# A change to a kernel

A Trainium2 kernel in raw Bass. Each change is traced through the code before it is run; then its result is given, and at the end why.

## The inputs

From the reference program:

~~~python
D_MODEL = 1024
BATCH = 1
SEQ = 1024
DEPTH = 2
DEC_BATCH = 8
DEC_SEQ = 8
PAST_LEN = 1024
PAGE_SIZE = 128
N_A_LAYERS = DEPTH // 2
N_B_LAYERS = DEPTH - N_A_LAYERS
N_HEADS = 16
HEAD_DIM = D_MODEL // N_HEADS
CONV_WIDTH = 3
D_FF = -(-8 * D_MODEL // (3 * 256)) * 256
PLE_DIM = 256
Q_BLOCK = 128
EPS = 1e-6
FORGET_BIAS_INIT = 3.0
kernel_name = "yoco_shortconv_forgetting_attn_step"
_drawn_inputs = setup_inputs
def setup_inputs(seed: int = 0) -> dict:
    key = jax.random.key(seed)
    ks = jax.random.split(key, 28)
    n_pages = PAST_LEN // PAGE_SIZE
    n_used = DEC_BATCH * n_pages
    n_pool = n_used + n_used // 4
    def nrm(k, shape, scale):
        return jax.random.normal(k, shape, jnp.float32) * scale
    return {
        'x_prompt': nrm(ks[0], (BATCH, SEQ, D_MODEL), 1.0),
        'x_sample': nrm(ks[1], (DEC_BATCH, DEC_SEQ, D_MODEL), 1.0),
        'state_conv': nrm(ks[2], (N_A_LAYERS, DEC_BATCH, CONV_WIDTH - 1, D_MODEL), 1.0),
        'cache_k': nrm(ks[3], (n_pool, PAGE_SIZE, N_HEADS, HEAD_DIM), 1.0),
        'cache_v': nrm(ks[4], (n_pool, PAGE_SIZE, N_HEADS, HEAD_DIM), 1.0),
        'cache_logf': jax.nn.log_sigmoid(FORGET_BIAS_INIT + nrm(ks[5], (n_pool, PAGE_SIZE, N_HEADS), 1.0)),
        'page_table': jax.random.permutation(ks[6], n_pool)[:n_used].reshape(DEC_BATCH, n_pages).astype(jnp.int32),
        'p_prompt': nrm(ks[7], (DEPTH, BATCH, SEQ, PLE_DIM), 1.0),
        'p_sample': nrm(ks[8], (DEPTH, DEC_BATCH, DEC_SEQ, PLE_DIM), 1.0),
        'norm_g': 1.0 + nrm(ks[9], (DEPTH, 4, D_MODEL), 0.02),
        'w_in': nrm(ks[10], (N_A_LAYERS, D_MODEL, 3 * D_MODEL), D_MODEL ** -0.5),
        'w_conv': nrm(ks[11], (N_A_LAYERS, CONV_WIDTH, D_MODEL), CONV_WIDTH ** -0.5),
        'w_out': nrm(ks[12], (N_A_LAYERS, D_MODEL, D_MODEL), D_MODEL ** -0.5),
        'g_kv': 1.0 + nrm(ks[13], (D_MODEL,), 0.02),
        'w_k': nrm(ks[14], (D_MODEL, D_MODEL), D_MODEL ** -0.5),
        'w_v': nrm(ks[15], (D_MODEL, D_MODEL), D_MODEL ** -0.5),
        'w_f': nrm(ks[16], (D_MODEL, N_HEADS), D_MODEL ** -0.5),
        'b_f': FORGET_BIAS_INIT + nrm(ks[17], (N_HEADS,), 0.1),
        'w_q': nrm(ks[18], (N_B_LAYERS, D_MODEL, D_MODEL), D_MODEL ** -0.5),
        'w_o': nrm(ks[19], (N_B_LAYERS, D_MODEL, D_MODEL), D_MODEL ** -0.5),
        'w_gate': nrm(ks[20], (DEPTH, D_MODEL, D_FF), D_MODEL ** -0.5),
        'w_up': nrm(ks[21], (DEPTH, D_MODEL, D_FF), D_MODEL ** -0.5),
        'w_down': nrm(ks[22], (DEPTH, D_FF, D_MODEL), D_FF ** -0.5),
        'w_ple': nrm(ks[23], (DEPTH, PLE_DIM, D_MODEL), PLE_DIM ** -0.5),
        'w_ple_gate': nrm(ks[24], (DEPTH, D_MODEL, D_MODEL), D_MODEL ** -0.5),
    }
def setup_inputs(seed=0):
    import zlib
    import numpy as np
    out = dict(_drawn_inputs(seed))
    spreads = {}
    factors = {'g_kv': 2.74}
    for name, (base, spread) in spreads.items():
        noise = np.random.default_rng([zlib.crc32(name.encode()), seed]).standard_normal(out[name].shape)
        drawn = base * np.exp(spread * noise) if base else spread * noise
        out[name] = __import__('jax').numpy.asarray(drawn.astype(out[name].dtype))
    for name, factor in factors.items():
        out[name] = (out[name] * factor).astype(out[name].dtype)
    return out
~~~

## The kernel

This version passes the check below. Parts that the changes do not touch are left out, as marked.

~~~python
from contextlib import ExitStack
import concourse.bass as bass
from concourse import mybir
F32 = mybir.dt.float32
F32R = mybir.dt.float32r
I32 = mybir.dt.int32
ALU = mybir.AluOpType
ACT = mybir.ActivationFunctionType
AX_X = mybir.AxisListType.X
ds = bass.ds
P = 128
D = 1024
C = D // P
SEQ = 1024
NB, NQ = 8, 8
NS = NB * NQ
T = SEQ + NS
# ... lines 18 to 24 left out
TILES = [(0, 384), (384, 384), (768, T - 768)]
NT = len(TILES)
# ... lines 27 to 31 left out
SLAB0, BLK0 = {}, {}
_s = _b = 0
for _name, _ns, _nb in STAGES:
    SLAB0[_name], BLK0[_name] = _s, _b
    _s, _b = _s + _ns, _b + _nb
SLABS, BLKS = _s, _b
RAWS = 3
HLS = 2
ACCS = 2 * NT
# ... lines 41 to 43 left out
XS0 = {"in": 0, "ffn0": 3, "pg0": 6, "kvq": 9, "o": 12, "ffn1": 15, "pg1": 18}
# ... lines 45 to 47 left out
JOINT = {"out": 0, "o": 1}
ROW_G, ROW_KV, ROW_CONV, ROW_STATE, NVEC = 0, 8, 9, 12, 28
REG = C * T * 4
B0 = 16640
A_H, A_XH, A_XL, A_Y, A_G = (B0 + i * REG for i in range(5))
A_RAW = B0 + 5 * REG
A_WH = A_RAW + RAWS * 4096
A_STG = A_WH + HLS * 4096
A_RB = A_STG + 8192
A_MISC = A_RB + 4352
def trunk(nc, ins, outs):
# ... lines 59 to 65 left out
    def sb(name, shape, dt, off):
        return nc.alloc_sbuf_tensor_at(name, shape, dt, offset=off)
    h = sb("h", [P, C, T], F32, A_H)
    xs_hi = sb("xs_hi", [P, C, T], F32R, A_XH)
    xs_lo = sb("xs_lo", [P, C, T], F32R, A_XL)
# ... lines 71 to 74 left out
    raw = [sb(f"raw{i}", [P, 1024], F32, A_RAW + 4096 * i) for i in range(RAWS)]
    w_hi = [sb(f"w_hi{i}", [P, 1024], F32R, A_WH + 4096 * i) for i in range(HLS)]
    w_lo = [sb(f"w_lo{i}", [P, 1024], F32R, A_RAW + 4096 * i) for i in range(RAWS)]
    bgate = sb("bgate", [P, C, T], F32, A_Y)
    mix_hi = sb("mix_hi", [P, C, T], F32R, A_Y)
    zconv = sb("zconv", [P, C, T], F32, A_G)
    mix_lo = sb("mix_lo", [P, C, T], F32R, A_G)
# ... lines 82 to 89 left out
    rbB = sb("rbB", [P, T], F32, A_RB)
# ... lines 91 to 95 left out
    hsq = [sb(f"hsq{i}", [P, 4, 384], F32, A_G + 17408 + 6144 * i) for i in range(2)]
    hs = [sb(f"hs{i}", [P, 384], F32, A_G + 29696 + 1536 * i) for i in range(NT)]
    p_nat = sb("p_nat", [P, NTB, PLE], F32, A_G + 17408)
    pT_hi = sb("pT_hi", [P, 2, T], F32R, A_G)
    pT_lo = sb("pT_lo", [P, 2, T], F32R, A_G + 8704)
# ... lines 101 to 106 stand in the diff
    rows_out = [sb(f"rows_out{i}", [P, D], F32, A_STG + 4096 * i) for i in range(2)]
# ... lines 108 to 179 left out
    with ExitStack() as ctx:
        psum = ctx.enter_context(nc.psum_tensor("psum", [P, 8, 512], F32))
        def sem(name):
            return ctx.enter_context(nc.semaphore(name))
        def acc(b, t):
            return psum[:, 3 * (b % 2) + t, 0:TILES[t][1]]
        raw_landed = [sem(f"raw_landed{i}") for i in range(RAWS)]
        hi_ready = sem("hi_ready")
        lo_ready = sem("lo_ready")
        slab_used = sem("slab_used")
        acc_ready = sem("acc_ready")
        acc_free = sem("acc_free")
# ... lines 192 to 203 left out
        xs_hi_ready, xs_ready = sem("xs_hi_ready"), sem("xs_ready")
        tile_squared, tile_summed = sem("tile_squared"), sem("tile_summed")
        tok_sum, tok_std = sem("tok_sum"), sem("tok_std")
        tok_ready, row_ready = sem("tok_ready"), sem("row_ready")
        y_scaled, row_kept = sem("y_scaled"), sem("row_kept")
# ... lines 209 to 215 stand in the diff
        conv_tr, conv_rows_done, conv_stored = sem("conv_tr"), sem("conv_rows_done"), sem("conv_stored")
# ... lines 217 to 222 left out
        ple_added = sem("ple_added")
# ... lines 224 to 283 left out
        def ready(blk, t, two=False, second=0):
            return blk * NT + (2 * t + second + 1 if two else second * NT + t + 1)
# ... lines 286 to 299 left out
        def _(sp):
            def cols(w, c0, n=P, k=C):
# ... lines 302 to 308 stand in the diff
                sp.dma_start(raw[slot][:, :].rearrange("p (k n) -> p k n", k=k), src)\
                    .then_inc(raw_landed[slot], 16)
            def plain(name, w, skip=0, take=C):
                for m in range(skip, take):
                    load(SLAB0[name] + m, cols(w, m * P), C, P)
# ... lines 314 to 388 left out
        def _(pool):
# ... lines 390 to 410 left out
            pool.wait_ge(conv_rows_done, 2)
# ... lines 412 to 439 stand in the diff
                pool.wait_ge(acc_ready, NT * (BLK0[f"pp{layer}"] - C))
                for tb, (t0, n) in enumerate(TOKB):
# ... lines 442 to 448 stand in the diff
                    pool.wait_ge(tr_act, tr0 + tb + 1)
# ... lines 450 to 453 left out
            pool.wait_ge(acc_free, ACCS + NT * (BLK0["k"] + 8))
# ... lines 455 to 544 left out
            pool.wait_ge(pt_ready, HEADG * H)
# ... lines 546 to 552 stand in the diff
            pool.wait_ge(rows_stored[1], 16 * NTB)
            pool.wait_ge(conv_stored, 32)
            pool.wait_ge(f_stored, 32)
# ... lines 556 to 566 stand in the diff
                if gain is None:
                    A(out[:, :], src[:, :], ACT.Copy).then_inc(hi_ready, 1)
                else:
# ... lines 570 to 572 left out
                    ins.then_inc(hi_ready, 1)
            def hi_run(n, count, gain=None):
                for j in range(n, n + count):
                    hi(j, gain)
            def block_squares(name, src, m, done, count):
                act_e.wait_ge(done, count)
                p = PQ[name]
                if m >= 3:
                    act_e.wait_ge(psq_added, 7 * p + m - 2)
                dst = SSUM[name] if m == 0 else PSQ[name][m % 2]
                A(dst[:, :], src[:, m, :], ACT.Square).then_inc(psq_ready, 1)
            def norm(name, seq, xs0, raw_split=False):
                s0, pending = STEP0[name], None
                for k, (kind, t) in enumerate(seq):
# ... lines 587 to 604 left out
                    if kind == "pre":
                        def pending(s=s, t=t, t0=t0, n=n):
                            act_e.wait_ge(rb_used, s + 1)
                            A(xs_hi[:, :, t0:t0 + n], xn[t % 2][:, :, 0:n], ACT.Copy).then_inc(xs_hi_ready, 1)
                    elif raw_split:
                        def pending(t=t, t0=t0, n=n):
                            act_e.wait_ge(h_ready, HR0[name] + t + 1)
                            A(xs_hi[:, :, t0:t0 + n], h[:, :, t0:t0 + n], ACT.Copy).then_inc(xs_hi_ready, 1)
                if pending is not None:
                    pending()
            def joint(name, y_, squares, post_row, pre_row, ffn_slab):
# ... lines 616 to 622 stand in the diff
                    A(dst[:, t0:t0 + n], acc(b0 + m, t), ACT.Square).then_inc(tile_squared, 1)
                    A(y_[:, m, t0:t0 + n], acc(b0 + m, t), ACT.Copy, scale=vecT[:, m, post_row:post_row + 1])\
                        .then_inc(acc_free, 1)
                def high(t, half):
                    t0, n = TILES[t]
                    act_e.wait_ge(h_dve, 6 * b + 2 * t + half + 1)
                    for c in range(4 * half, 4 * half + 4):
                        ins = A(xs_hi[:, c, t0:t0 + n], h[:, c, t0:t0 + n], ACT.Copy,
                                scale=vecT[:, c, pre_row:pre_row + 1])
                    ins.then_inc((xs_half, xs_hi_ready)[half], 1)
                def h_squares(t, half):
                    t0, n = TILES[t]
# ... lines 635 to 670 stand in the diff
                A(tok_dev[:, c:c + NT], psum[:, 6, c:c + NT], ACT.Sqrt, bias=eps_c[:, :], scale=1.0 / D)\
                    .then_inc(tok_std, 1)
            def keep_row(q):
                t0, n = TILES[q % 6 - NT]
                act_e.wait_ge(row_ready, q + 1)
                A(rbB[:, t0:t0 + n], psum[:, 7, 0:n], ACT.Copy).then_inc(row_kept, 1)
# ... lines 677 to 694 left out
            A(vecT[:, :, :].rearrange("p c n -> p (c n)"), psum[:, 6, 0:C * NVEC], ACT.Copy).then_inc(vec_done, 1)
# ... lines 696 to 698 left out
            with act_e.Fori(0, C // 2) as i:
                for u in range(2):
                    for j in range(3):
                        hi(3 * u + j + 1, None, i, 6)
# ... lines 703 to 708 stand in the diff
                    .then_inc(conv_rows_done, 1)
            act_e.wait_ge(conv_stored, 32)
            joint("out", y_mix, psq, ROW_G + 1, ROW_G + 2, SLAB0["ffn0"])
            def ffn(layer):
                name = f"ffn{layer}"
                n0, b0 = SLAB0[name], BLK0[name]
                def gate_up(n, blk, chunk, par, i=None, first=False):
                    for j in range(2):
                        two = first and j == 0
# ... lines 718 to 731 stand in the diff
                            A(hid_hi[par][:, j, t0:t0 + nn], act[:, t0:t0 + nn], ACT.Copy)\
# ... lines 733 to 748 left out
            def ple(layer):
# ... lines 750 to 761 left out
                def split_hi(t):
                    t0, n = TILES[t]
                    act_e.wait_ge(ple_added, NT * (C - 1) + t + 1)
                    A(xs_hi[:, :, t0:t0 + n], h[:, :, t0:t0 + n], ACT.Copy).then_inc(xs_hi_ready, 1)
                for m in range(C):
# ... lines 767 to 772 stand in the diff
                        if q >= NT:
                            act_e.wait_ge(ple_added, q + 1 - NT)
# ... lines 775 to 781 stand in the diff
                    block_squares("n_kv", h, C - 1, ple_added, NT * C)
# ... lines 783 to 909 left out
        def _(dve):
# ... lines 911 to 913 left out
            def lo(n, gain=None, i=None, per=0):
                part_hi, part = w_hi[n % HLS], raw[n % RAWS]
                out = w_lo[n % RAWS]
                dve.wait_ge(hi_ready, n + 1 if i is None else i * per + (n + 1))
                if gain is None:
                    V.tensor_tensor(out[:, :], part[:, :], part_hi[:, :].bitcast(F32), ALU.subtract).then_inc(lo_ready, 1)
                else:
                    for c in range(C):
                        k = slice(c * P, (c + 1) * P)
                        ins = V.scalar_tensor_tensor(out[:, k], part[:, k], vecT[:, c, gain:gain + 1],
                                                     part_hi[:, k].bitcast(F32), ALU.mult, ALU.subtract)
                    ins.then_inc(lo_ready, 1)
# ... lines 926 to 928 left out
            def tile_ready(blk, t, last=False, two=False, second=0):
                dve.wait_ge(acc_ready, ready(blk, t, two, second))
                if last:
                    dve.sem_inc(slab_used, 1)
# ... lines 933 to 968 left out
            def add_squares(name, m):
                p = PQ[name]
                dve.wait_ge(psq_ready, 8 * p + m + 1)
                if m >= 2:
                    dve.wait_ge(psq_added, 7 * p + m - 1)
                V.tensor_tensor(SSUM[name][:, :], SSUM[name][:, :], PSQ[name][m % 2][:, :], ALU.add)\
                    .then_inc(psq_added, 1)
# ... lines 976 to 1059 left out
            def plain(name, dst, gain_next, scale=None, gain=None, squares=None, after=None, skip=0,
                      scale_of=None):
                n0, b0 = SLAB0[name], BLK0[name]
                for m in range(C):
# ... lines 1064 to 1067 left out
                    elif gain_next != "none":
                        lo_run(n0 + m + 1, 1, gain_next)
# ... lines 1070 to 1076 stand in the diff
                            V.scalar_tensor_tensor(dst[:, m, t0:t0 + n], acc(b0 + m, t), scale, rbB[:, t0:t0 + n],
                                                   ALU.mult, ALU.mult).then_inc(acc_free, 1)
# ... lines 1079 to 1084 left out
            def inverse_dev(q):
                c = tok_col(q)
                dve.wait_ge(tok_std, q + 1)
                V.reciprocal(tok_inv[:, c:c + NT], tok_dev[:, c:c + NT]).then_inc(tok_ready, 1)
            def joint(name, y_, squares, pre_row, xs0):
                b, n0, b0 = JOINT[name], SLAB0[name], BLK0[name]
                def sum_tile(m, t):
                    t0, n = TILES[t]
                    dve.wait_ge(tile_squared, 24 * b + NT * m + t + 1)
                    if m >= 2:
                        dve.wait_ge(tile_summed, 21 * b + NT * (m - 2) + t + 1)
                    V.tensor_tensor(ssum[:, t0:t0 + n], ssum[:, t0:t0 + n], squares[m % 2][:, t0:t0 + n], ALU.add)\
                        .then_inc(tile_summed, 1)
                def scaled(t, half):
# ... lines 1099 to 1105 stand in the diff
                    t0, n = TILES[t]
# ... lines 1107 to 1149 stand in the diff
                n0, b0, c0 = SLAB0[name], BLK0[name], layer * 22
                def gate_up(slab, blk, chunk, par, i=None, first=False):
                    for j in range(2):
                        two = first and j == 0
                        if not first:
                            lo(slab + 2 * j + 1, None, i, 12)
# ... lines 1156 to 1171 stand in the diff
                                .then_inc(gated, 1)
                        for t, (t0, n) in enumerate(TILES):
# ... lines 1174 to 1193 stand in the diff
                                V.tensor_tensor(hid_lo[par][:, j, t0:t0 + n], act[:, t0:t0 + n],
                                                hid_hi[par][:, j, t0:t0 + n].bitcast(F32), ALU.subtract)\
# ... lines 1196 to 1221 left out
            def ple(layer):
# ... lines 1223 to 1244 left out
                for m in range(C):
                    if n0 + m + 1 < SLABS:
                        lo_run(n0 + m + 1, 1, ROW_KV if n0 + m + 1 == SLAB0["k"] else None)
                    for t, (t0, n) in enumerate(TILES):
# ... lines 1249 to 1254 left out
                        dve.wait_ge(ple_mul, q + 1)
# ... lines 1256 to 1261 stand in the diff
                        add_squares("n_kv", m - 1)
# ... lines 1263 to 1274 stand in the diff
                dve.wait_ge(rb_ready, k + 1)
                dve.sem_inc(rb_used, 1)
# ... lines 1277 to 1457 left out
        def _(pe):
            M = nc.tensor.matmul
            def three(out, wh, wl, xh, xl, first, last):
                M(out, wh, xh, start=first, stop=False)
                M(out, wh, xl, start=False, stop=False)
                return M(out, wl, xh, start=False, stop=last)
            def slab(n, i=None, per=0):
                pe.wait_ge(lo_ready, n + 1 if i is None else i * per + (n + 1))
            def weights(n, k):
                return w_hi[n % HLS][:, k], w_lo[n % RAWS][:, k]
            def tile_in_parts(blocks, xh, xl, xs0, t):
                t0, n = TILES[t]
                pe.wait_ge(xs_hi_ready, xs0 + t + 1)
                for out, sl in blocks:
                    for c in range(C):
                        wh, wl = weights(sl, slice(c * P, (c + 1) * P))
                        M(out, wh, xh[:, c, t0:t0 + n], start=c == 0, stop=False)
                        M(out, wl, xh[:, c, t0:t0 + n], start=False, stop=False)
                pe.wait_ge(xs_ready, xs0 + t + 1)
                for out, sl in blocks:
                    for c in range(C):
# ... lines 1479 to 1487 stand in the diff
                        for c in range(C):
                            wh, wl = weights(sl, slice(c * P, (c + 1) * P))
                            ins = three(acc(par, t), wh, wl, xh[:, c, t0:t0 + n], xl[:, c, t0:t0 + n],
                                        c == 0, c == C - 1)
                        ins.then_inc(acc_ready, 1)
# ... lines 1493 to 1545 left out
            def plain(name, xh, xl, xs0=None, after=None, start=0, stop=C, after_tile=None):
                for m in range(start, stop):
                    slab(SLAB0[name] + m)
                    block8(BLK0[name] + m, m, SLAB0[name] + m, xh, xl, xs0, after_tile)
                    if after:
                        after(m)
# ... lines 1552 to 1569 left out
            def token_sums(q, src):
# ... lines 1571 to 1573 left out
                for j, off in enumerate(tok_blocks(t)):
                    c = tok_col(q, j)
                    ins = M(psum[:, 6, c:c + 1], src[:, off:off + P], ones[:, 0:1], start=True, stop=True)
                ins.then_inc(tok_sum, 1)
            def post_sums(b, t):
                pe.wait_ge(tile_summed, 21 * b + NT * 6 + t + 1)
                token_sums(6 * b + t, ssum[:, TILES[t][0]:TILES[t][0] + TILES[t][1]])
            def pre_sums(b, t):
                pe.wait_ge(hsq_summed, 15 * b + 5 * t + 5)
                token_sums(6 * b + NT + t, hs[t])
            def token_rows(q):
                b, k = q // 6, q % 6
                pe.wait_ge(tok_ready, q + 1)
                if 0 < k <= NT:
                    pe.wait_ge(y_scaled, 6 * b + 2 * k)
                elif q:
                    pe.wait_ge(row_kept, NT * b + k - NT)
                for j, off in enumerate(tok_blocks(q % NT)):
                    c = tok_col(q, j)
# ... lines 1593 to 1614 stand in the diff
                        wh, wl = weights(n + u, slice(c * P, (c + 1) * P))
                        M(acc(blk + u, t), wh, xs_hi[:, c, t0:t0 + nn], start=c == 0, stop=False)
                        M(acc(blk + u, t), wl, xs_hi[:, c, t0:t0 + nn], start=False, stop=False)
                def low(u, t):
                    t0, nn = TILES[t]
                    for c in range(C):
                        wh, _ = weights(n + u, slice(c * P, (c + 1) * P))
                        ins = M(acc(blk + u, t), wh, xs_lo[:, c, t0:t0 + nn], start=False, stop=c == C - 1)
# ... lines 1623 to 1671 stand in the diff
                        slab(n + s, i, 12)
                        for m in range(4):
                            for t, (t0, nn) in enumerate(TILES):
                                pe.wait_ge(acc_free, blk * NT + ((4 * s + m) * NT + t + 1))
# ... lines 1676 to 1687 left out
            def ple(layer):
# ... lines 1689 to 1701 left out
                for m in range(C):
# ... lines 1703 to 1710 left out
                    for t, (t0, n) in enumerate(TILES):
# ... lines 1712 to 1714 left out
                        for c in range(C):
                            wh, wl = weights(n0 + m, slice(c * P, (c + 1) * P))
                            ins = three(acc(1, t), wh, wl, xs_hi[:, c, t0:t0 + n], xs_lo[:, c, t0:t0 + n], c == 0, c == C - 1)
                        ins.then_inc(acc_ready, 1)
# ... lines 1719 to 1725 stand in the diff
            plain("k", xs_hi, xs_lo, XS0["kvq"], after_tile=kv_squares)
            pe.wait_ge(wf_lo_s, 1)
            pe.wait_ge(rb_used, STEP0["n_kv"] + NT)
# ... lines 1729 to 1958 left out
# ... lines 1959 to 1966 stand in the diff
            pe.wait_ge(acc_free, ACCS + NT * BLKS)
# ... lines 1968 to 1979 left out
    arrays, ins, outs = {}, [], []
# ... lines 1981 to 1989 left out
~~~

## The check

Each version is built for the chip and then run in the instruction-level simulator with its race detector on. The run must end, and the outputs must be finite and agree with the reference within bounds. A version can fail by a data race, a semaphore race, a deadlock, NaN or inf, wrong values, a read of memory that it has not written, or a refusal by the build. The simulator fills memory that was never written with NaN and refuses most reads of bytes that still belong to an earlier tile. The race detector takes semaphore waits and drains, with what follows from them, as order. Queue order serves between TensorE's matmuls and transposes, except in the row-tile case below; on another engine it does not order a compute instruction's write after an earlier compute instruction's read, whatever the distance. It also counts as data races, when nothing orders them, two engines on one PSUM bank and 32-partition quadrant, reads included; two matmuls from different row tiles of one tiling mode into one bank and quadrant; and two Pool instructions in which different Q7 cores both read or both write the same 16 partitions, the cores being counted from each operand's start partition. A wait on an engine's compute instruction covers its earlier compute instructions. Most reads of SBUF or PSUM bytes last written under another tensor's name are refused, padding included.

## Change 1, to the kernel above

~~~diff
--- before.py
+++ after.py
@@ -101,6 +101,7 @@
     wp_hi = sb("wp_hi", [P, 2, 1024], F32R, A_G + 17408)
     wp_lo = sb("wp_lo", [P, 2, 1024], F32R, A_G + 25600)
     hid_hi = [sb(f"hid_hi{i}", [P, 2, T], F32R, A_G + 17408 * i) for i in range(2)]
+    up_raw = sb("up_raw", [P, T], F32, A_G + 8704)
     sig = [sb(f"sig{i}", [P, 2, T], F32, A_G + 17408 * i) for i in range(2)]
     hid_lo = [sb(f"hid_lo{i}", [P, 2, T], F32R, A_G + 17408 * i + 8704) for i in range(2)]
     act = sb("act", [P, T], F32, A_STG)
@@ -209,7 +210,7 @@
         h_dve = sem("h_dve")
         xs_half = sem("xs_half")
         hsq_ready, hsq_summed = sem("hsq_ready"), sem("hsq_summed")
-        gated = sem("gated")
+        gate_taken, gate_scaled, gated = sem("gate_taken"), sem("gate_scaled"), sem("gated")
         conv_step = sem("conv_step")
         z_hi = sem("z_hi")
         mix_ready = sem("mix_ready")
@@ -302,7 +303,9 @@
                 return w[:, ds(c0, n)].rearrange("(k p) n -> p k n", p=P)
             def load(n, src, k, width, i=None, per=0):
                 slot = n % RAWS
-                if i is not None:
+                if n in (SLAB0["ffn0"] + 1, SLAB0["ffn1"] + 1) and i is None:
+                    sp.wait_ge(acc_ready, ready(BLK0["out" if n < SLAB0["o"] else "o"] + 6, 2, True))
+                elif i is not None:
                     sp.wait_ge(slab_used, i * per + n)
                 elif n >= RAWS:
                     sp.wait_ge(slab_used, n)
@@ -412,28 +415,11 @@
             pool.dma_start(conv_prompt[0, 0], conv_rows[0:2, :]).then_inc(conv_stored, 16)
             pool.dma_start(conv_sample[0].rearrange("b t d -> (b t) d"), conv_rows[2:2 + 2 * NB, :])\
                 .then_inc(conv_stored, 16)
-            def joint(b, ffn_slab):
-                pool.wait_ge(hi_ready, ffn_slab + 2)
-                nc.gpsimd.tensor_tensor(w_lo[(ffn_slab + 1) % RAWS][:, :], raw[(ffn_slab + 1) % RAWS][:, :],
-                                        w_hi[(ffn_slab + 1) % HLS][:, :].bitcast(F32), ALU.subtract).then_inc(lo_ready, 1)
-                pool.wait_ge(lo_ready, ffn_slab + 2)
-                for t, (t0, n) in enumerate(TILES):
-                    done = 15 * b + 5 * t
-                    for half in range(2):
-                        x = hsq[half]
-                        pool.wait_ge(hsq_ready, 6 * b + 2 * t + half + 1)
-                        nc.gpsimd.tensor_tensor(x[:, 0:2, 0:n], x[:, 0:2, 0:n], x[:, 2:4, 0:n], ALU.add)\
-                            .then_inc(hsq_summed, 1)
-                        pool.wait_ge(hsq_summed, done + 2 * half + 1)
-                        if half == 0:
-                            nc.gpsimd.tensor_tensor(hs[t][:, 0:n], x[:, 0, 0:n], x[:, 1, 0:n], ALU.add)\
-                                .then_inc(hsq_summed, 1)
-                            pool.wait_ge(hsq_summed, done + 2)
-                            continue
-                        nc.gpsimd.tensor_tensor(x[:, 0, 0:n], x[:, 0, 0:n], x[:, 1, 0:n], ALU.add).then_inc(hsq_summed, 1)
-                        pool.wait_ge(hsq_summed, done + 4)
-                        nc.gpsimd.tensor_tensor(hs[t][:, 0:n], hs[t][:, 0:n], x[:, 0, 0:n], ALU.add).then_inc(hsq_summed, 1)
-                        pool.wait_ge(hsq_summed, done + 5)
+            def joint(ffn_slab):
+                pool.wait_ge(hi_ready, ffn_slab + 1)
+                nc.gpsimd.tensor_tensor(w_lo[ffn_slab % RAWS][:, :], raw[ffn_slab % RAWS][:, :],
+                                        w_hi[ffn_slab % HLS][:, :].bitcast(F32), ALU.subtract).then_inc(lo_ready, 1)
+                pool.wait_ge(lo_ready, ffn_slab + 1)
             def ffn(layer):
                 pool.wait_ge(h_dve, 6 * layer + 6)
                 pool.memset(y[:, :, :], 0.0).then_inc(y_zero, 1)
@@ -442,7 +428,7 @@
                     src = p_prompt[layer, 0, t0:t0 + n, :] if tb < 8 else \
                         p_sample[layer].rearrange("b t d -> (b t) d")
                     pool.dma_start(p_nat[0:n, tb, :], src).then_inc(p_landed, 16)
-            joint(0, SLAB0["ffn0"])
+            joint(SLAB0["ffn0"])
             ffn(0)
             def store_rows(tr0, prompt, sample):
                 for tb, (t0, n) in enumerate(TOKB):
@@ -546,7 +532,7 @@
             pool.wait_ge(v_stored, 16 * 8)
             with pool.Fori(0, NB) as b:
                 load_v(b)
-            joint(1, SLAB0["ffn1"])
+            joint(SLAB0["ffn1"])
             ffn(1)
             store_rows(TR_Y, y_prompt[0], y_sample.rearrange("b t d -> (b t) d"))
             pool.wait_ge(rows_stored[0], 16 * (NTB + 1))
@@ -556,11 +542,14 @@
         @block.scalar
         def _(act_e):
             A = nc.scalar.activation
-            def hi(n, gain=None, i=None, per=0):
+            def hi(n, gain=None, i=None, per=0, multiplied=None):
                 out, src = w_hi[n % HLS], raw[n % RAWS]
                 if i is None:
                     act_e.wait_ge(raw_landed[n % RAWS], n // RAWS * 16 + 16)
-                    act_e.wait_ge(slab_used, n + 1)
+                    if multiplied is None:
+                        act_e.wait_ge(slab_used, n + 1)
+                    else:
+                        act_e.wait_ge(acc_ready, multiplied)
                 else:
                     act_e.wait_ge(raw_landed[n % RAWS], i * (per // RAWS * 16) + (n // RAWS * 16 + 16))
                     act_e.wait_ge(slab_used, i * per + (n + 1))
@@ -616,7 +605,7 @@
                 b, n0, b0 = JOINT[name], SLAB0[name], BLK0[name]
                 def take(m, t):
                     t0, n = TILES[t]
-                    act_e.wait_ge(acc_ready, ready(b0 + m, t))
+                    act_e.wait_ge(acc_ready, ready(b0 + m, t) if m < 6 else ready(b0 + 6, t, True, m - 6))
                     if m >= 3:
                         act_e.wait_ge(tile_summed, 21 * b + NT * (m - 3) + t + 1)
                     dst = ssum if m == 0 else squares[m % 2]
@@ -635,36 +624,53 @@
                     if t:
                         act_e.wait_ge(hsq_summed, 15 * b + 5 * (t - 1) + (2, 5)[half])
                     A(hsq[half][:, :, 0:n], h[:, 4 * half:4 * half + 4, t0:t0 + n], ACT.Square).then_inc(hsq_ready, 1)
-                for m in range(C):
-                    hi(n0 + m + 1)
+                def first_taken(u, t):
+                    t0, n = TILES[t]
+                    act_e.wait_ge(acc_ready, ready(b0 + 8, t, True, u))
+                    A((act, up_raw)[u][:, t0:t0 + n], acc(u, t), ACT.Copy).then_inc(acc_free, 1)
+                for m in range(6):
+                    if name == "o" or m:
+                        hi(n0 + m + 1)
                     for t in range(NT):
-                        if m < C - 1:
-                            take(m, t)
+                        take(m, t)
+                hi(n0 + 7)
                 A(warm[:, b:b + 1], eps_c[:, :], ACT.Sqrt)
+                take(6, 0)
                 take(7, 0)
                 deviation(6 * b)
+                take(6, 1)
                 take(7, 1)
+                high(0, 0)
                 deviation(6 * b + 1)
-                high(0, 0)
+                hi(ffn_slab, multiplied=ready(b0 + 6, 2, True))
+                take(6, 2)
+                high(0, 1)
+                hi(ffn_slab + 1, multiplied=ready(b0 + 6, 2, True, 1))
                 take(7, 2)
-                hi(ffn_slab + 1)
                 deviation(6 * b + 2)
-                high(0, 1)
                 h_squares(0, 0)
                 h_squares(0, 1)
                 high(1, 0)
+                first_taken(0, 0)
+                first_taken(1, 0)
                 high(1, 1)
+                high(2, 0)
+                first_taken(0, 1)
+                first_taken(1, 1)
+                high(2, 1)
+                hi(ffn_slab + 2, multiplied=ready(b0 + 8, 2, True))
+                first_taken(0, 2)
+                first_taken(1, 2)
+                hi(ffn_slab + 3, multiplied=ready(b0 + 8, 2, True, 1))
                 h_squares(1, 0)
-                high(2, 0)
-                high(2, 1)
                 h_squares(1, 1)
+                deviation(6 * b + 3)
                 h_squares(2, 0)
-                deviation(6 * b + 3)
                 h_squares(2, 1)
                 keep_row(6 * b + 3)
-                hi(ffn_slab + 2)
                 deviation(6 * b + 4)
                 keep_row(6 * b + 4)
+                deviation(6 * b + 5)
             def deviation(q):
                 act_e.wait_ge(tok_sum, q + 1)
                 c = tok_col(q)
@@ -703,6 +709,7 @@
                     act_e.wait_ge(conv_step, i * (2 * CONV_STEPS) + (u + 1) * CONV_STEPS)
                     m = i * 2 + u
                     A(mix_hi[:, ds(m, 1), :], zconv[:, ds(m, 1), :], ACT.Copy).then_inc(z_hi, 1)
+            hi_run(SLAB0["out"] + 1, 1)
             for j in range(2):
                 act_e.wait_ge(conv_tr, j + 1)
                 A(conv_rows[:, 512 * j:512 * j + 512], psum[0:2 + 2 * NB, 6 + j, :], ACT.Copy)\
@@ -718,14 +725,14 @@
                         if not first:
                             hi(n + 2 * j + 1, None, i, 12)
                         for t, (t0, nn) in enumerate(TILES):
-                            if two and t == 2:
-                                deviation(6 * layer + 5)
-                                keep_row(6 * layer + 5)
-                            act_e.wait_ge(acc_free, blk * NT + (ACCS + 2 * j * NT + t + 1))
+                            if two:
+                                if t == 2:
+                                    keep_row(6 * layer + 5)
+                                act_e.wait_ge(gate_scaled, NT * layer + t + 1)
+                            else:
+                                act_e.wait_ge(acc_free, blk * NT + (ACCS + 2 * j * NT + t + 1))
                             A(sig[par][:, j, t0:t0 + nn], act[:, t0:t0 + nn], ACT.Sigmoid).then_inc(sig_ready, 1)
-                        if two:
-                            hi(n + 3)
-                        else:
+                        if not two:
                             hi(n + 2 * j + 2, None, i, 12)
                         for t, (t0, nn) in enumerate(TILES):
                             act_e.wait_ge(act_ready, chunk * NT + (j * NT + t + 1))
@@ -767,6 +774,8 @@
                     if n0 + m + 1 < SLABS:
                         nxt = n0 + m + 1
                         hi(nxt, ROW_KV if nxt == SLAB0["k"] else None)
+                    if layer == 0 and m == C - 1:
+                        block_squares("n_kv", h, C - 2, ple_added, NT * (C - 1))
                     for t, (t0, n) in enumerate(TILES):
                         q = (layer * C + m) * NT + t
                         act_e.wait_ge(acc_ready, NT * (b0 + 2 * m + 1) + t + 1)
@@ -775,7 +784,7 @@
                         A(act[:, t0:t0 + n], acc(b0 + 2 * m + 1, t), ACT.Sigmoid).then_inc(ple_sig, 1)
                         if layer == 0 and m == C - 1 and t:
                             split_hi(t - 1)
-                    if layer == 0 and m:
+                    if layer == 0 and 0 < m < C - 1:
                         block_squares("n_kv", h, m - 1, ple_added, NT * m)
                 if layer == 0:
                     split_hi(NT - 1)
@@ -1070,7 +1079,7 @@
                     for t, (t0, n) in enumerate(TILES):
                         if scale_of and m == 0:
                             scale_of(t)
-                        tile_ready(b0 + m, t, t == NT - 1)
+                        tile_ready(b0 + m, t, t == NT - 1 and not (scale_of and m == 0))
                         if scale is None:
                             V.tensor_copy(dst[:, m, t0:t0 + n], acc(b0 + m, t)).then_inc(acc_free, 1)
                         else:
@@ -1099,7 +1108,7 @@
                     t0, n = TILES[t]
                     k = slice(4 * half, 4 * half + 4)
                     dve.wait_ge(row_ready, 6 * b + t + 1)
-                    dve.wait_ge(acc_free, ACCS + ready(b0 + 7, t))
+                    dve.wait_ge(acc_free, ACCS + ready(b0 + 6, t, True, 1))
                     rb = psum[:, 7, 0:n].rearrange("p (o n) -> p o n", o=1).broadcast_to([P, 4, n])
                     V.tensor_tensor(y_[:, k, t0:t0 + n], y_[:, k, t0:t0 + n], rb, ALU.mult).then_inc(y_scaled, 1)
                 def added(t, half):
@@ -1107,43 +1116,77 @@
                     k = slice(4 * half, 4 * half + 4)
                     dve.wait_ge(y_scaled, 6 * b + 2 * t + half + 1)
                     V.tensor_tensor(h[:, k, t0:t0 + n], h[:, k, t0:t0 + n], y_[:, k, t0:t0 + n], ALU.add).then_inc(h_dve, 1)
-                def low(t):
+                def low(t, chunks=range(C)):
                     t0, n = TILES[t]
-                    dve.wait_ge(xs_hi_ready, xs0 + t + 1)
-                    for c in range(C):
+                    if chunks[0] == 0:
+                        dve.wait_ge(xs_half, NT * b + t + 1)
+                    if chunks[-1] == C - 1:
+                        dve.wait_ge(xs_hi_ready, xs0 + t + 1)
+                    for c in chunks:
                         ins = V.scalar_tensor_tensor(xs_lo[:, c, t0:t0 + n], h[:, c, t0:t0 + n],
                                                      vecT[:, c, pre_row:pre_row + 1],
                                                      xs_hi[:, c, t0:t0 + n].bitcast(F32), ALU.mult, ALU.subtract)
-                    ins.then_inc(xs_ready, 1)
-                for m in range(C - 1):
+                    if chunks[-1] == C - 1:
+                        ins.then_inc(xs_ready, 1)
+                for m in range(6):
                     lo(n0 + m + 1)
                     for t in range(NT):
                         tile_ready(b0 + m, t, t == NT - 1)
                         if m:
                             sum_tile(m, t)
-                lo(n0 + C)
+                def h_sums(t):
+                    n, done = TILES[t][1], 15 * b + 5 * t
+                    for half in range(2):
+                        x = hsq[half]
+                        dve.wait_ge(hsq_ready, 6 * b + 2 * t + half + 1)
+                        V.tensor_tensor(x[:, 0:2, 0:n], x[:, 0:2, 0:n], x[:, 2:4, 0:n], ALU.add).then_inc(hsq_summed, 1)
+                        dve.wait_ge(hsq_summed, done + 2 * half + 1)
+                        if half == 0:
+                            V.tensor_tensor(hs[t][:, 0:n], x[:, 0, 0:n], x[:, 1, 0:n], ALU.add).then_inc(hsq_summed, 1)
+                            continue
+                        V.tensor_tensor(x[:, 0, 0:n], x[:, 0, 0:n], x[:, 1, 0:n], ALU.add).then_inc(hsq_summed, 1)
+                        dve.wait_ge(hsq_summed, done + 4)
+                        V.tensor_tensor(hs[t][:, 0:n], hs[t][:, 0:n], x[:, 0, 0:n], ALU.add).then_inc(hsq_summed, 1)
+                ffn_slab = n0 + 8
+                lo(n0 + 7)
+                sum_tile(6, 0)
                 sum_tile(7, 0)
                 inverse_dev(6 * b)
-                sum_tile(7, 1)
+                sum_tile(6, 1)
                 scaled(0, 0)
                 added(0, 0)
-                inverse_dev(6 * b + 1)
-                tile_ready(b0 + 7, 2, True)
+                sum_tile(7, 1)
                 scaled(0, 1)
                 added(0, 1)
+                inverse_dev(6 * b + 1)
+                tile_ready(b0 + 6, 2, True, True)
+                scaled(1, 0)
+                scaled(1, 1)
+                sum_tile(6, 2)
+                low(0, range(4))
+                tile_ready(b0 + 6, 2, True, True, 1)
+                dve.wait_ge(lo_ready, ffn_slab + 1)
+                lo(ffn_slab + 1)
+                low(0, range(4, C))
                 sum_tile(7, 2)
-                scaled(1, 0)
                 added(1, 0)
-                scaled(1, 1)
                 added(1, 1)
                 inverse_dev(6 * b + 2)
-                low(0)
                 scaled(2, 0)
                 scaled(2, 1)
+                low(1)
                 added(2, 0)
                 added(2, 1)
-                low(1)
                 low(2)
+                h_sums(0)
+                tile_ready(b0 + 8, 2, True, True)
+                lo(ffn_slab + 2)
+                h_sums(1)
+                inverse_dev(6 * b + 3)
+                tile_ready(b0 + 8, 2, True, True, 1)
+                lo(ffn_slab + 3)
+                h_sums(2)
+                inverse_dev(6 * b + 4)
             joint("out", y_mix, psq, ROW_G + 2, XS0["ffn0"])
             def ffn(layer):
                 name = f"ffn{layer}"
@@ -1156,16 +1199,16 @@
                         for t, (t0, n) in enumerate(TILES):
                             if two:
                                 if t == 1:
-                                    tile_ready(blk, 2, True, True)
-                                    lo(slab + 2)
-                                inverse_dev(6 * layer + NT + t)
+                                    inverse_dev(6 * layer + NT + 2)
                                 dve.wait_ge(row_kept, NT * layer + t + 1)
-                            tile_ready(blk + 2 * j, t, t == NT - 1 and not two, two)
+                                dve.wait_ge(acc_free, blk * NT + (ACCS + 2 * t + 2))
+                                V.tensor_tensor(act[:, t0:t0 + n], act[:, t0:t0 + n], rbB[:, t0:t0 + n], ALU.mult)\
+                                    .then_inc(gate_scaled, 1)
+                                continue
+                            tile_ready(blk + 2 * j, t, t == NT - 1)
                             dve.wait_ge(hid_ready, chunk * NT + (j * NT + t + 1))
                             V.tensor_tensor(act[:, t0:t0 + n], acc(2 * j, t), rbB[:, t0:t0 + n], ALU.mult)\
                                 .then_inc(acc_free, 1)
-                        if two:
-                            tile_ready(blk, 2, True, True, 1)
                         for t, (t0, n) in enumerate(TILES):
                             dve.wait_ge(sig_ready, chunk * NT + (j * NT + t + 1))
                             V.tensor_tensor(act[:, t0:t0 + n], act[:, t0:t0 + n], sig[par][:, j, t0:t0 + n], ALU.mult)\
@@ -1174,20 +1217,22 @@
                             dve.wait_ge(gated, chunk * (2 * NT) + (j * 2 * NT + t + 1))
                             V.tensor_tensor(act[:, t0:t0 + n], act[:, t0:t0 + n], rbB[:, t0:t0 + n], ALU.mult)\
                                 .then_inc(gated, 1)
-                        if two:
-                            lo(slab + 3)
-                        else:
+                        if not two:
                             lo(slab + 2 * j + 2, None, i, 12)
-                        dve.wait_ge(acc_free, blk * NT + (ACCS + (2 * j + 1) * NT))
+                        if not two:
+                            dve.wait_ge(acc_free, blk * NT + (ACCS + (2 * j + 1) * NT))
                         for t in range(NT + 1):
                             if t < NT:
                                 t0, n = TILES[t]
-                                tile_ready(blk + 2 * j + (0 if two else 1), t, t == NT - 1 and not two, two, 1 if two else 0)
+                                if not two:
+                                    tile_ready(blk + 2 * j + 1, t, t == NT - 1)
                                 dve.wait_ge(gated, chunk * (2 * NT) + (j * 2 * NT + NT + t + 1))
-                                V.tensor_tensor(act[:, t0:t0 + n], act[:, t0:t0 + n], acc(2 * j + 1, t), ALU.mult)\
+                                V.tensor_tensor(act[:, t0:t0 + n], act[:, t0:t0 + n],
+                                                up_raw[:, t0:t0 + n] if two else acc(2 * j + 1, t), ALU.mult)\
                                     .then_inc(act_ready, 1)
                                 dve.wait_ge(act_ready, chunk * NT + (j * NT + t + 1))
-                                dve.sem_inc(acc_free, 1)
+                                if not two:
+                                    dve.sem_inc(acc_free, 1)
                             if t > 0:
                                 t0, n = TILES[t - 1]
                                 dve.wait_ge(hid_hi_ready, chunk * NT + (j * NT + t))
@@ -1256,6 +1301,8 @@
                         dve.sem_inc(acc_free, 2)
                         V.tensor_tensor(h[:, m, t0:t0 + n], h[:, m, t0:t0 + n], act[:, t0:t0 + n], ALU.add)\
                             .then_inc(ple_added, 1)
+                        if layer == 0 and m == C - 1 and t == 0:
+                            add_squares("n_kv", C - 2)
                         if layer == 0 and m == C - 1 and t:
                             split_lo(t - 1)
                     if layer == 0 and 1 < m < C - 1:
@@ -1263,12 +1310,13 @@
                 if layer == 0:
                     split_lo(NT - 1)
                     lo_run(SLAB0["k"] + 1, 1, ROW_KV)
-                    add_squares("n_kv", C - 2)
                     add_squares("n_kv", C - 1)
             ffn(0)
             ple(0)
             def kv_scale(t):
                 t0, n = TILES[t]
+                if t == 0:
+                    tile_ready(BLK0["k"], 2, True)
                 k = STEP0["n_kv"] + t
                 dve.wait_ge(std_ready, k + 1)
                 V.reciprocal(rbB[:, t0:t0 + n], psum[:, 6 + k % 2, 0:n]).then_inc(rb_ready, 1)
@@ -1479,9 +1527,12 @@
                         wh, _ = weights(sl, slice(c * P, (c + 1) * P))
                         ins = M(out, wh, xl[:, c, t0:t0 + n], start=False, stop=c == C - 1)
                     ins.then_inc(acc_ready, 1)
-            def block8(blk, par, sl, xh, xl, xs0=None, after_tile=None):
+            def block8(blk, par, sl, xh, xl, xs0=None, after_tile=None, behind_pair=None):
                 for t, (t0, n) in enumerate(TILES):
-                    pe.wait_ge(acc_free, blk * NT + (t + 1))
+                    if behind_pair is None:
+                        pe.wait_ge(acc_free, blk * NT + (t + 1))
+                    else:
+                        pe.wait_ge(acc_free, (blk - behind_pair) * NT + (2 * t + behind_pair + 1))
                     if xs0 is not None:
                         tile_in_parts([(acc(par, t), sl)], xh, xl, xs0, t)
                     else:
@@ -1593,22 +1644,26 @@
                     ins = M(psum[:, 7, off:off + P], tok_inv[:, c:c + 1].broadcast_to([P, P]), ident[:, :],
                             start=True, stop=True)
                 ins.then_inc(row_ready, 1)
-            def last_block(name, xh, xl):
-                b, blk, n = JOINT[name], BLK0[name] + 7, SLAB0[name] + 7
+            def last_pair(name, xh, xl):
+                b, blk, n = JOINT[name], BLK0[name] + 6, SLAB0[name] + 6
                 slab(n)
                 for t, (t0, nn) in enumerate(TILES):
-                    pe.wait_ge(acc_free, blk * NT + t + 1)
-                    for c in range(C):
-                        if t and c == 4:
-                            post_sums(b, t - 1)
-                        elif t == 1 and c == 7:
-                            token_rows(6 * b)
-                        wh, wl = weights(n, slice(c * P, (c + 1) * P))
-                        ins = three(acc(blk, t), wh, wl, xh[:, c, t0:t0 + nn], xl[:, c, t0:t0 + nn], c == 0, c == C - 1)
-                    ins.then_inc(acc_ready, 1)
+                    for u in range(2):
+                        if u and t:
+                            token_rows(6 * b + t - 1)
+                        elif u:
+                            slab(n + 1)
+                        pe.wait_ge(acc_free, (blk + u) * NT + t + 1)
+                        for c in range(C):
+                            if t and u == 0 and c == 4:
+                                post_sums(b, t - 1)
+                            wh, wl = weights(n + u, slice(c * P, (c + 1) * P))
+                            ins = three(acc(blk + u, t), wh, wl, xh[:, c, t0:t0 + nn], xl[:, c, t0:t0 + nn],
+                                        c == 0, c == C - 1)
+                        ins.then_inc(acc_ready, 1)
             def first_pair(layer):
                 name = f"ffn{layer}"
-                n, blk, xs0, q = SLAB0[name], BLK0[name], XS0[name], 6 * layer
+                n, blk, xs0 = SLAB0[name], BLK0[name], XS0[name]
                 def high(u, t, half):
                     t0, nn = TILES[t]
                     for c in range(4 * half, 4 * half + 4):
@@ -1623,49 +1678,48 @@
                     ins.then_inc(acc_ready, 1)
                 slab(n)
                 for t in range(NT):
-                    pe.wait_ge(acc_free, blk * NT + t + 1)
+                    pe.wait_ge(acc_free, blk * NT + 2 * t + 1)
                     pe.wait_ge(xs_half, NT * layer + t + 1)
                     high(0, t, 0)
-                    if t == 0:
-                        token_rows(q + 1)
-                        post_sums(layer, 2)
                     pe.wait_ge(xs_hi_ready, xs0 + t + 1)
                     high(0, t, 1)
                     if t == 0:
-                        token_rows(q + 2)
                         slab(n + 1)
                     elif t == 2:
-                        token_rows(q + 3)
                         pe.wait_ge(xs_ready, xs0 + t + 1)
                         low(0, t)
-                    pe.wait_ge(acc_free, (blk + 1) * NT + t + 1)
+                    pe.wait_ge(acc_free, blk * NT + 2 * t + 2)
                     high(1, t, 0)
                     high(1, t, 1)
-                    if t == 2:
-                        pre_sums(layer, 1)
-                    else:
+                    if t == 0:
+                        post_sums(layer, 2)
+                    if t < 2:
                         pe.wait_ge(xs_ready, xs0 + t + 1)
                         low(0, t)
                     low(1, t)
-                    if t == 1:
-                        pre_sums(layer, 0)
-                token_rows(q + 4)
-            plain("out", mix_hi, mix_lo, start=1, stop=C - 1)
+                    if t == 0:
+                        token_rows(6 * layer + 2)
+            plain("out", mix_hi, mix_lo, start=1, stop=C - 2)
             pe.wait_ge(conv_rows_done, 2)
-            last_block("out", mix_hi, mix_lo)
+            last_pair("out", mix_hi, mix_lo)
             def ffn(layer):
                 name = f"ffn{layer}"
                 n0, b0, c0 = SLAB0[name], BLK0[name], layer * 22
-                def last_row(par, t):
-                    if t == 0:
-                        pre_sums(layer, 2)
-                        token_rows(6 * layer + 5)
+                def pre_rows(u, t):
+                    q = 6 * layer + NT
+                    if u == 2:
+                        if t:
+                            token_rows(q + t - 1)
+                        pre_sums(layer, t)
+                    elif t == 0:
+                        token_rows(q + 2)
                 def gate_up(n, blk, i=None, first=False):
                     if first:
                         first_pair(layer)
                     for u in range(2 if first else 0, 4):
                         slab(n + u, i, 12)
-                        block8(blk + u, u, n + u, xs_hi, xs_lo, None, last_row if first and u == 2 else None)
+                        block8(blk + u, u, n + u, xs_hi, xs_lo, None, pre_rows if first else None,
+                               u - 2 if first else None)
                 def down(n, blk, chunks, par, i=None):
                     pe.wait_ge(hid_ready, chunks * NT + NT)
                     for s in range(2):
@@ -1719,7 +1773,7 @@
             ffn(0)
             ple(0)
             def kv_squares(m, t):
-                if m == 0 and t == 2:
+                if m == 1 and t == 0:
                     norm("n_kv", POST, (0, 1))
                 elif m == 1 and t == 1:
                     norm("n_kv", POST, (2,))
@@ -1959,8 +2013,8 @@
             sample_probs(NB - 1, na, nv)
             sample_pv(NB - 1, na, nv)
             out_back(NB - 1)
-            plain("o", xs_hi, xs_lo, XS0["o"], stop=C - 1)
-            last_block("o", xs_hi, xs_lo)
+            plain("o", xs_hi, xs_lo, XS0["o"], stop=C - 2)
+            last_pair("o", xs_hi, xs_lo)
             ffn(1)
             ple(1)
             pe.wait_ge(ple_added, 2 * C * NT)
~~~

### Trace

1. The diff, hunk by hunk.
- `up_raw` [P, T] F32 is added at A_G + 8704.
- Semaphores `gate_taken` and `gate_scaled` are added.
- SP `load` for slab ffn+1 waits on `acc_ready` in pair order.
- Pool `joint` shrinks to one low split of slab `ffn_slab`. The hsq sums leave Pool.
- `hi` gets a `multiplied` wait on `acc_ready`.
- ACT `take` uses pair order for m = 6, 7. The tail of `joint` is reordered. `first_taken` copies acc banks into `act` and `up_raw`.
- The first `hi` of "out" moves before the `conv_rows` copies.
- ACT `gate_up` waits `gate_scaled` in the first pair.
- ACT and DVE `ple` and `kv_scale` move squares and one slab increment.
- DVE `scaled`, `low`, the main loop and the tail of `joint` change, and `h_sums` is added.
- DVE `gate_up` reads `act` and `up_raw` instead of PSUM.
- PE `block8` gets `behind_pair`. `last_block` becomes `last_pair`, and `first_pair`, `pre_rows` and `kv_squares` are rescheduled.
- Both callers now stop the plain blocks at C - 2.

2. `up_raw` bytes. It covers A_G + 8704 to 13056 and so aliases `hid_lo[0][:, 0, :]`. It also aliases `mix_lo[:, 2, :]`. Could ACT overwrite `mix_lo` while PE reads it? `first_taken` waits `acc_ready` at `ready(b0 + 8, t, True, u)`, an increment that PE makes after all "out" matmuls, and matmuls complete in program order by the Trainium skill's TensorE page. In DVE `gate_up`, `hid_lo` tile t-1 is written after `dve.wait_ge(act_ready, ...)` for the multiply that read `up_raw` tile t-1, if par is 0 there; that call is left out. Closed as far as printed.

3. PE order in `last_pair`. With B = (b0 + 6)·3, `acc_ready` rises in the order (6,0), (7,0), (6,1), (7,1), (6,2), (7,2) to B+1..B+6. `ready(b0 + 6, t, True, u)` = B + 2t + u + 1, which matches `take`. PE's free wait `(blk + u) * NT + t + 1` less ACCS = 6 asks for tile t of block b0+4+u, and ACT frees blocks 0..5 in plain order first. These waits are consistent.

4. `first_pair` waits `acc_free` at (b0+8)·3 + 2t + 1. Less 6 this is B + 2t + 1, so take(6,t) is done, and +2 gives take(7,t). Consistent.

5. `tile_squared`, raised once in each `take`. For b = 0, m = 0..5 raise it to 18. Then the printed ACT tail gives take(6,0) = 19, take(7,0) = 20, take(6,1) = 21, take(7,1) = 22, take(6,2) = 23, take(7,2) = 24. Who waits on these? `sum_tile` is outside every hunk and still has `dve.wait_ge(tile_squared, 24 * b + NT * m + t + 1)`. Its values are:
- (6,0): 19, correct.
- (7,0): 22, although its square is number 20.
- (6,1): 20, its square being number 21.
- (7,1): 23.
- (6,2): 21, its square being number 23.
- (7,2): 24.

Is the low wait of (6,1) a race? DVE runs `sum_tile(7, 0)` first, which has already waited 22. For (6,2), `sum_tile(7, 1)` earlier waited 23. The waits that are too low are covered. The ones that are too high remain: sum(7,0) requires take(7,1).

6. What stands in front of take(7,1) on ACT? The order is `take(6, 0)`, `take(7, 0)`, `deviation(6 * b)`, `take(6, 1)`, `take(7, 1)`. `deviation(0)` begins with `act_e.wait_ge(tok_sum, q + 1)`, so it waits tok_sum >= 1.

7. Who raises `tok_sum` to 1? PE does, in `post_sums(b, 0)`, called in `last_pair` at t = 1, u = 0, c = 4. `post_sums` is also outside every hunk: `pe.wait_ge(tile_summed, 21 * b + NT * 6 + t + 1)`, so it waits 19. `tile_summed` rises once per `sum_tile`: m = 1..5 gives 15, sum(6,0) gives 16, sum(7,0) 17, sum(6,1) 18, sum(7,1) 19. So 19 means four sums of the tail, not two.

8. The state by hand, b = 0:
- DVE finishes sum(6,0), so tile_summed is 16, and stops in `sum_tile(7, 0)` at tile_squared >= 22.
- ACT has done take(7,0), so tile_squared is 20, and stops in `deviation(0)` at tok_sum >= 1.
- PE stops in `post_sums(0, 0)` at tile_summed >= 19.

Does any other printed line raise one of the three? The `then_inc` calls for `tile_squared` and `tile_summed` are in `take` and `sum_tile`, and `tok_sum` is raised in `token_sums`. An increment by a fourth engine would break the old m-major counts, which fit exactly: 24 squares and 21 sums per joint. In the old order sum(7,0) was the 19th sum and waited the 22nd square, take(7,0), which stood before `deviation(6 * b)`. The constants are right for the old order and wrong for the paired one. The ring DVE → ACT → PE → DVE is closed, independent of timing.

9. Can the machine stop earlier, or can a race come before it? The moved `hi_run(SLAB0["out"] + 1, 1)` waits `slab_used` and the landed slab; the `slab_used` increments of the conv stage are left out. `joint` then skips that `hi` for "out" at m = 0 through `if name == "o" or m`, so each slab is split once: m = 1..5 do slabs n0+2..n0+6, then `hi(n0 + 7)`. DVE `lo` covers n0+1..n0+6, then n0+7. These match.

10. Later places, briefly. Bank 6 sums alternate with `token_rows`: post 0, row 0, post 1, row 1, post 2, row 2, pre 0, row 3, pre 1, row 4, pre 2, row 5. Each row waits `tok_ready`, so ACT's read of bank 6 precedes the next PE write. Bank 7 is guarded by `y_scaled` >= 6b + 2k for k = 1..3, then by `row_kept`. `low(0, range(4))` waits `xs_half`, raised after the `high` of those chunks. `h_sums` omits a wait after the half-0 write of `hs`, but the half-1 wait for done + 4 covers it. No earlier fault appears here.

11. Weighing. The pairing of the last two blocks was carried into `acc_ready` and `acc_free`, but not into the `tile_squared` wait of `sum_tile` or the `tile_summed` wait of `post_sums`. The first joint should stop with ACT in `deviation(0)`, PE in `post_sums(0, 0)` and DVE in `sum_tile(7, 0)`. This is certain on every schedule, and nothing printed fails before it. The forecast is a deadlock.

Verdict before the run: it deadlocks (chance of passing: 3 in 100).

### Result

The version deadlocked.

~~~text
DeadlockException: Deadlock detected!
simulate(): machine quiescent with 42 timeline(s) still parked — deadlock:
  core 0 I-10928: parked on SemWait { wait: SyncWait { sync_type: semaphore, id: 138, ant_name: Some("tile_summed"), wait_mode: sem_ge_imm, wait_value: Some(19), wait_reg: None }, receive_overhead_ns: 29 }
  core 0 I-1873: parked on SemWait { wait: SyncWait { sync_type: semaphore, id: 103, ant_name: Some("hi_ready"), wait_mode: sem_ge_imm, wait_value: Some(33), wait_reg: 
~~~

## Trying a fix

Steps 5 to 8 found it: I-10928 is PE's `post_sums(0, 0)`, parked at `tile_summed` 19. `hi_ready` 33 is likely Pool, waiting behind ACT; the message is cut there. Paired counts are needed, also in `sum_tile`'s `tile_summed` wait: sum(6,1) is number 18, yet sum(7,1) asks 17.

~~~diff
--- before.py
+++ after.py
@@ -1100,7 +1100,7 @@
                 def sum_tile(m, t):
                     t0, n = TILES[t]
-                    dve.wait_ge(tile_squared, 24 * b + NT * m + t + 1)
+                    dve.wait_ge(tile_squared, 24 * b + (NT * m + t + 1 if m < 6 else NT * 6 + 2 * t + m - 5))
                     if m >= 2:
-                        dve.wait_ge(tile_summed, 21 * b + NT * (m - 2) + t + 1)
+                        dve.wait_ge(tile_summed, 21 * b + (NT * (m - 2) + t + 1 if m < 7 else NT * 5 + 2 * t + 1))
                     V.tensor_tensor(ssum[:, t0:t0 + n], ssum[:, t0:t0 + n], squares[m % 2][:, t0:t0 + n], ALU.add)\
                         .then_inc(tile_summed, 1)
@@ -1628,5 +1628,5 @@
                 ins.then_inc(tok_sum, 1)
             def post_sums(b, t):
-                pe.wait_ge(tile_summed, 21 * b + NT * 6 + t + 1)
+                pe.wait_ge(tile_summed, 21 * b + NT * 5 + 2 * t + 2)
                 token_sums(6 * b + t, ssum[:, TILES[t][0]:TILES[t][0] + TILES[t][1]])
             def pre_sums(b, t):
~~~

`sum_tile` now waits squares 19 to 24 in the order of `take`, and `post_sums` waits sums 17, 19 and 21. PE can therefore finish tile 0's sum before ACT reaches take(7,1), so the ring opens. The later waits of the joint close by hand. The risk is a hidden race in left-out layout, chiefly over `act`, `up_raw` and the square buffers, which the first stop kept from showing. A pass is the likelier end. Chance of passing: 77 in 100.

The patched version passed the check.

The run confirms that the joints now end and that no later fault shows in the simulator; the patched version was not run on a chip. The patch cures the cycle and gives up nothing of the change. The text before the patch names sum(7,1) as too low; the same line also raises sum(7,2) from 18 to 20. No run tested that line alone. Naming Pool rests on the left-out slab table.

## Why change 1 failed

A wait for a count stands for one certain increment only while the increments come in the order the count assumes. This comes from the code: no increment can meet waits that close a ring, and a chip would hang as well. Before the change the sums of the last two blocks ran block by block over the tiles, so the m-major counts fitted.

The trace in hindsight. The forecast was right. Steps 5 to 8 decided it, and they hold. Step 11's list of counts left behind is incomplete: the `tile_summed` wait in `sum_tile` belongs in it. For `sum_tile(7, 1)` the wait on `y_scaled` in `added(0, 0)` still covers the earlier write of `ssum`. `sum_tile(7, 2)` waits for 18, while sum(6,2), whose write it reads, is number 20, and once `post_sums(0, 1)` waits for 19 in place of 20, no printed wait between the two covers it; the patched version waits for 20. Both waits lie behind the deadlock, so the failing run shows nothing of them. The message confirms PE's wait; its printed part does not show the ACT and DVE waits of the ring. Step 2 rested partly on a left-out call for par, and step 9 on left-out `slab_used` increments; the later pass shows that neither stops the simulator.

To carry over. When a change reorders the instructions that raise a counting semaphore, recompute every wait on that semaphore, including those in helpers that the diff does not touch. Here these were `sum_tile` and `post_sums`, whose waits on `tile_squared` and `tile_summed` had to follow the paired order.
